# A change to a kernel

A Trainium2 kernel in Tile. Each change is traced through the code before it is run; then its result is given, and at the end why.

## The inputs

From the reference program:

~~~python
D_MODEL = 1024
BATCH = 1
SEQ = 2048
DEPTH = 1
GRID_W = 64
CTX_LEN = 256
D_HYENA = 512
D_GLA = D_MODEL - D_HYENA
GLA_HEADS = 4
GLA_DK = D_GLA // 2
GLA_DV = D_GLA
GLA_HEAD_DK = GLA_DK // GLA_HEADS
GLA_HEAD_DV = GLA_DV // GLA_HEADS
GATE_RANK = 16
GATE_NORMALIZER = 16.0
GLA_CHUNK = 64
SHORT_CONV = 3
FILTER_EMB = 33
FILTER_BANDS = (FILTER_EMB - 1) // 2
FILTER_HIDDEN = 64
FAST_DECAY_PCT = 0.3
SLOW_DECAY_PCT = 1.5
DECAY_TARGET = 1e-2
D_FF = 4 * D_MODEL
EPS = 1e-6
PROJ_WIDTHS = (3 * D_HYENA, GLA_DK, GLA_DK, GLA_DV, GLA_DV, GATE_RANK, GATE_RANK)
PROJ_SPLITS = tuple(int(s) for s in np.cumsum(PROJ_WIDTHS)[:-1])
N_IN = sum(PROJ_WIDTHS)
kernel_name = 'hybrid_hyena_gla_prefix_dit'
_drawn_inputs = setup_inputs
def setup_inputs(seed: int = 0) -> dict:
    key = jax.random.key(seed)
    ks = jax.random.split(key, 29)
    D = D_MODEL
    L = DEPTH
    def nrm(i, shape, scale):
        return scale * jax.random.normal(ks[i], shape, jnp.float32)
    return {
        'x': nrm(0, (BATCH, SEQ, D), 1.0),
        'c': nrm(1, (BATCH, D), 1.0),
        'ctx': nrm(2, (BATCH, CTX_LEN, D), 1.0),
        'c_ctx': nrm(3, (D,), 1.0),
        'w_ada': nrm(4, (L, D, 6 * D), 0.5 * D ** -0.5),
        'b_ada': nrm(5, (L, 6 * D), 0.02),
        'norm_mix': 1.0 + nrm(6, (L, D), 0.05),
        'norm_mlp': 1.0 + nrm(7, (L, D), 0.05),
        'w_in': nrm(8, (L, D, N_IN), D ** -0.5),
        'conv_w': nrm(9, (L, SHORT_CONV, 3 * D_HYENA), SHORT_CONV ** -0.5),
        'conv_b': nrm(10, (L, 3 * D_HYENA), 0.02),
        'filt_w1': nrm(11, (L, FILTER_EMB, FILTER_HIDDEN), FILTER_EMB ** -0.5),
        'filt_b1': nrm(12, (L, FILTER_HIDDEN), 0.1),
        'filt_w2': nrm(13, (L, FILTER_HIDDEN, FILTER_HIDDEN), FILTER_HIDDEN ** -0.5),
        'filt_b2': nrm(14, (L, FILTER_HIDDEN), 0.1),
        'filt_w3': nrm(15, (L, FILTER_HIDDEN, FILTER_HIDDEN), FILTER_HIDDEN ** -0.5),
        'filt_b3': nrm(16, (L, FILTER_HIDDEN), 0.1),
        'filt_freq': 1.0 + nrm(17, (L, FILTER_HIDDEN), 0.1),
        'filt_wout': nrm(18, (L, FILTER_HIDDEN, 2 * D_HYENA), FILTER_HIDDEN ** -0.5),
        'hyena_bias': nrm(19, (L, D_HYENA), 0.5),
        'gk_w_fwd': nrm(20, (L, GATE_RANK, GLA_DK), GATE_RANK ** -0.5),
        'gk_b_fwd': nrm(21, (L, GLA_DK), 0.1),
        'gk_w_bwd': nrm(22, (L, GATE_RANK, GLA_DK), GATE_RANK ** -0.5),
        'gk_b_bwd': nrm(23, (L, GLA_DK), 0.1),
        'gla_norm': 1.0 + nrm(24, (L, GLA_HEAD_DV), 0.05),
        'w_out': nrm(25, (L, D, D), D ** -0.5),
        'w_mlp1': nrm(26, (L, D, D_FF), D ** -0.5),
        'w_mlp2': nrm(27, (L, D_FF, D), D_FF ** -0.5),
        'norm_final': 1.0 + nrm(28, (D,), 0.05),
    }
def setup_inputs(seed=0):
    import zlib
    import numpy as np
    out = dict(_drawn_inputs(seed))
    spreads = {}
    factors = {'ctx': 6.812,
     'c_ctx': 8.0,
     'conv_b': 3.144,
     'gk_w_fwd': 3.499,
     'gk_b_fwd': 8.0,
     'gk_w_bwd': 3.904,
     'gk_b_bwd': 8.0,
     'gla_norm': 8.0,
     'norm_mlp': 3.457}
    for name, (base, spread) in spreads.items():
        noise = np.random.default_rng([zlib.crc32(name.encode()), seed]).standard_normal(out[name].shape)
        drawn = base * np.exp(spread * noise) if base else spread * noise
        out[name] = __import__('jax').numpy.asarray(drawn.astype(out[name].dtype))
    for name, factor in factors.items():
        out[name] = (out[name] * factor).astype(out[name].dtype)
    return out
~~~

## The kernel

This version passes the check below. Parts that the changes do not touch are left out, as marked.

~~~python
import math
from contextlib import ExitStack
from itertools import islice
import numpy as np
import concourse.bass as bass
from concourse import mybir
from concourse._compat import with_exitstack
F32 = mybir.dt.float32
F32R = mybir.dt.float32r
I32 = mybir.dt.int32
AF = mybir.ActivationFunctionType
ALU = mybir.AluOpType
PSUM = bass.MemoryType.PSUM
DRAM = bass.MemoryType.DRAM
P = 128
D = 1024
T = 2048
TC = 256
KD = D // P
DH = 512
NH = 4
FF = 4096
L = 4096
# ... lines 24 to 29 left out
def constants():
    f4 = np.float32
    c = {}
    c["ident"] = np.eye(P, dtype=f4)
    t = np.linspace(0.0, 1.0, T, dtype=f4)
    w = (f4(2.0 * math.pi) * np.arange(T, dtype=f4) / f4(T)).astype(f4)
    fr = np.linspace(1e-4, 15, 16, dtype=f4)
    ang = (w[:, None] * fr[None, :]).astype(f4)
    z = np.concatenate([t[:, None], np.cos(ang), -np.sin(ang)], axis=1).astype(f4)
    m = np.minimum(T - np.arange(T), T - 1)
    c["zt"] = np.ascontiguousarray(np.concatenate([z.T, z[m].T], axis=0))
# ... lines 41 to 44 left out
    tk = np.concatenate([t[32 * j + r], t[np.minimum(T - (32 * j + r), T - 1)]], axis=0)
# ... lines 46 to 51 left out
    kr = np.stack([np.arange(32), np.where(np.arange(32) == 0, 32, np.arange(32) + 32)], axis=1).reshape(64)
# ... lines 53 to 55 left out
    c["dft_k"] = ka.reshape(128, 128).astype(f4)
# ... lines 57 to 59 left out
    c["dft_u"] = ua.reshape(128, 256).astype(f4)
# ... lines 61 to 63 left out
    for k in range(1, 32):
        th = 2 * np.pi * np.outer(n2, k + 64 * np.arange(64)) / L
        co, si = np.cos(th), np.sin(th)
# ... lines 67 to 70 left out
        ib[k, :64, :64] = co.T
        ib[k, 64:, :64] = -si.T
        ib[k, :64, 64:] = si.T
        ib[k, 64:, 64:] = co.T
    for i in range(63):
        h = 0 if i < 31 else 64
        f = 64 * (i + 1) if i < 31 else 32 + 64 * (i - 31)
        th = 2 * np.pi * n2 * f / L
        fb[0, h:h + 64, i] = np.cos(th)
        fb[0, h:h + 64, 64 + i] = -np.sin(th)
        ib[0, i, h:h + 64] = 2 * np.cos(th)
        ib[0, 64 + i, h:h + 64] = -2 * np.sin(th)
# ... lines 83 to 95 left out
    c["dft_y"] = ia.reshape(128, 64).astype(f4)
    mf = np.ones((P, 512), f4)
    mf[:, 0::64] = 0.0
    c["reset"] = mf
    s = (np.arange(P) % 64)[:, None, None]
    q = np.arange(64)[None, None, :]
    af = np.broadcast_to((s <= q), (P, 8, 64)).reshape(P, 512)
    ab = np.broadcast_to((s >= q), (P, 8, 64)).reshape(P, 512)
    c["attm"] = np.ascontiguousarray(np.stack([af, ab], axis=1).astype(np.int32))
    return c
SILC, B_ADA, NMIX, NMLP, CONVW, CONVB, HB, GKB, FLT, TKC, IDC, NPRM = (
    0, 16, 64, 72, 80, 116, 128, 132, 136, 140, 172, 300)
def layout(x):
# ... lines 109 to 113 left out
    col = lambda v: v.reshape(-1, P).T
    prm = np.zeros((P, NPRM), f4)
    for at, v in ((SILC, x["c"]), (SILC + 8, x["c_ctx"]), (B_ADA, x["b_ada"]), (NMIX, x["norm_mix"]),
# ... lines 117 to 119 left out
        prm[:, at:at + v.shape[1]] = v
    for i, nm in enumerate(("filt_b1", "filt_b2", "filt_b3", "filt_freq")):
        prm[:64, FLT + i] = prm[64:, FLT + i] = x[nm][0]
    prm[:, TKC:TKC + 32] = c["tk"]
    prm[:, IDC:IDC + P] = c["ident"]
    o["prm"] = prm
    fpk = np.zeros((P, 1536), f4)
    for i, nm in enumerate(("filt_w1", "filt_w2", "filt_w3")):
        w = x[nm][0]
        n = w.shape[0]
        fpk[0:n, i * P:i * P + 64] = w
        fpk[n:2 * n, i * P + 64:(i + 1) * P] = w
    fpk[:64, 384:896] = x["filt_wout"][0][:, :DH]
    fpk[64:, 384:896] = x["filt_wout"][0][:, DH:]
    fpk[:, 896:1024] = c["dft_k"]
    fpk[:, 1024:1536] = c["negdelta"]
    o["fpk"] = fpk
    gw = np.zeros((P, 2, 256), f4)
    for i in range(4):
        gw[32 * i:32 * i + 16, 0] = x["gk_w_fwd"][0]
        gw[32 * i + 16:32 * i + 32, 1] = x["gk_w_bwd"][0]
    o["gw"] = gw
    blk = lambda w: np.ascontiguousarray(w.reshape(-1, P, w.shape[1]).transpose(1, 0, 2))
    wa = x["w_ada"][0]
    o["wada1"] = np.stack([blk(wa[:, i * 256:(i + 1) * 256]) for i in range(8)])
    o["wada2"] = np.stack([blk(wa[:, 2 * D + i * P:2 * D + (i + 1) * P]) for i in range(32)])
    wi = x["w_in"][0]
    o["wi_vg"] = np.stack([blk(wi[:, 2048 + i * 264:2048 + (i + 1) * 264]) for i in range(4)])
    two = lambda a, b: np.concatenate([blk(wi[:, a:a + P]), blk(wi[:, b:b + P])], axis=2)
# ... lines 149 to 158 stand in the diff
W = dict(filt=14.0, n0=0.74, ms=4, m0=0.3, mpe=5, ma=1.6, mb=0.1, ctx=70.0, kern=80.0, c_norm=0.5, c_gap=5.0,
         c_proj=2.7, c_gate=1.0, k_gen=1.0, k_turn=0.86, k_gap=1.51, conv=80.0, u=1.0, k=1.0, y=1.0, att=127.0,
         start=0.03, pd=0.9, scan=1.5, wts=3.4, outs=3.18, back=0.78, sq=2, wo=5.53, end=8.98, warm=14)
def staged(n, *stages, w=1.0):
    m = len(stages)
    for t in range(n + m - 1):
        for k in range(m):
            if stages[k] and 0 <= t - k < n:
                stages[k](t - k)
        yield w
def run(*streams):
    live = [[e[0], e[1], e[2] if len(e) > 2 else 0.0] for e in streams]
    while live:
        s = min(live, key=lambda e: e[2])
        try:
            s[2] += next(s[0]) / s[1]
        except StopIteration:
            live.remove(s)
@with_exitstack
def hybrid_block(ctx: ExitStack, tc, a, out, dbg=None):
    nc = tc.nc
    dma = nc.sync.dma_start
    mm = nc.tensor.matmul
    tr = nc.tensor.transpose
    act = nc.scalar.activation
    dve = nc.vector
    gps = nc.gpsimd
    def probe(name, ap):
        if dbg is not None and name in dbg:
            dma(dbg[name], ap)
    def mm3(ps, lh, ll, rh, rl, first, last):
        mm(ps, lh, rh, start=first, stop=False)
        mm(ps, lh, rl, start=False, stop=False)
        mm(ps, ll, rh, start=False, stop=last)
    def split(hi, lo, src):
        nc.scalar.copy(hi, src)
        dve.tensor_sub(lo, src, hi.bitcast(F32))
    dr = ctx.enter_context(tc.tile_pool(name="dram", bufs=1, space=DRAM))
    d_s = dr.tile([32, 128, DH], F32, name="d_s")
    d_s0 = dr.tile([1, DH], F32, name="d_s0")
    d_q = dr.tile([2, 256, T], F32, name="d_q")
    d_ki = dr.tile([2, 256, T], F32, name="d_ki")
    d_kt = dr.tile([NH, P, 16, 2, 64], F32, name="d_kt")
    d_dec = dr.tile([2, 256, 32], F32, name="d_dec")
    d_v = dr.tile([T, 512], F32, name="d_v")
    d_og = dr.tile([T, 512], F32, name="d_og")
    d_u = dr.tile([DH, T], F32, name="d_u")
# ... lines 206 to 212 stand in the diff
    def sb(name, side="left", stack=ctx):
        return stack.enter_context(tc.tile_pool(name=name, bufs=1, side=side, reuse_waits="tile"))
    cp = sb("const")
    prm = cp.tile([P, NPRM], F32, name="prm")
    dma(prm[:], a["prm"])
    ident = prm[:, IDC:IDC + P]
    mhalf = cp.tile([P, 8], F32, name="mhalf")
    gps.memset(mhalf[:], -0.5)
    ones = cp.tile([P, P], F32, name="ones")
    gps.memset(ones[:], 1.0)
    sil = cp.tile([P, 16], F32, name="sil")
    mod = cp.tile([P, 16, 2], F32, name="mod")
    scl = cp.tile([P, 2, 8], F32, name="scl")
    mod2 = cp.tile([P, 32], F32, name="mod2")
    scl2 = cp.tile([P, 8], F32, name="scl2")
    normc = cp.tile([P, 4], F32, name="normc")
    s0 = cp.tile([P, NH, P], F32, name="s0")
    ua = cp.tile([P, 256], F32, name="ua")
    iy = cp.tile([P, 64], F32, name="iy")
    def rstd_of(pool, ss, n, scale, tag):
        v = pool.tile([P, n], F32, tag=tag, bufs=4, name=tag)
        gps.tensor_scalar(v[:], ss, scale, EPS, op0=ALU.mult, op1=ALU.add)
        gps.tensor_tensor(v[:], v[:], mhalf[:, 0:n], op=ALU.pow)
        return v
    e1 = ctx.enter_context(ExitStack())
    wp = sb("wp", stack=e1)
    sp = sb("sp", stack=e1)
    hpa = sb("hta", stack=e1)
    def ht_block(pool):
        return [pool.tile([P, KD, 512], F32R, tag=t, bufs=1, name=t) for t in ("hth", "htl")]
    def load_w(src):
        n = src.shape[-1]
        hi = wp.tile([P, KD, 264], F32R, tag="whi", bufs=2, name="whi")
        lo = wp.tile([P, KD, 264], F32R, tag="wlo", bufs=2, name="wlo")
        for h in range(2):
            raw = wp.tile([P, 4, 264], F32, tag="raw", bufs=1, name="raw")
            ks = slice(4 * h, 4 * h + 4)
            dma(raw[:, :, 0:n], src[:, ks, :])
            split(hi[:, ks, 0:n], lo[:, ks, 0:n], raw[:, :, 0:n])
        return hi, lo
    gw = wp.tile([P, 2, 256], F32, name="gw")
    def gate_chain(pool, d, j, z, n, mask):
# ... lines 255 to 257 left out
        act(t1[:, 0:n], z, AF.Abs, bias=b)
        act(t1[:, 0:n], t1[:, 0:n], AF.Exp, scale=-1.0)
        act(t1[:, 0:n], t1[:, 0:n], AF.Ln, bias=1.0)
        dve.tensor_scalar(lg[:, 0:n], z, b, 0.0, op0=ALU.add, op1=ALU.min)
        gps.tensor_sub(lg[:, 0:n], lg[:, 0:n], t1[:, 0:n])
        st = 1 if d == 0 else -1
        dve.tensor_tensor_scan(t1[:, 0:n][:, ::st], mask, lg[:, 0:n][:, ::st], 0.0, op0=ALU.mult, op1=ALU.add)
# ... lines 265 to 267 left out
    def norm_in(src, nt, junk):
        xs = []
        for i in range(nt):
            xt = sp.tile([P, D], F32, tag="xt", bufs=4, name="xt")
            dma(xt[:], src[i * P:(i + 1) * P, :])
            ss = sp.tile([P, 1], F32, tag="ss", bufs=4, name="ss")
            act(junk, xt[:], AF.Square, accum_out=ss[:])
            rs = rstd_of(sp, ss[:], 1, 1.0 / D, "rs")
            dve.tensor_scalar(xt[:], xt[:], rs[:], None, op0=ALU.mult)
            xs.append(xt)
        return xs
    def norm_out(xs, hi, lo, s):
        n = len(xs) * P
        for k in range(KD):
            pp = pt("xp")
            for i, xt in enumerate(xs):
                tr(pp[:, i * P:(i + 1) * P], xt[:, k * P:(k + 1) * P], ident)
            tt = sp.tile([P, 512], F32, tag="tt", bufs=2, name="tt")
            act(tt[:, 0:n], pp[:, 0:n], AF.Identity, bias=mod[:, k, s:s + 1], scale=scl[:, s, k:k + 1])
            dve.tensor_copy(hi[:, k, 0:n], tt[:, 0:n])
            dve.tensor_sub(lo[:, k, 0:n], tt[:, 0:n], hi[:, k, 0:n].bitcast(F32))
            yield W["c_norm"]
    def flat(t):
        return t[:].rearrange("p k n -> p (k n)")[:, 0:D]
    act(sil[:], prm[:, SILC:SILC + 16], AF.Silu)
    with ExitStack() as ek:
        xp = sb("xp", stack=ek)
        kp = sb("kp", side="right", stack=ek)
        g = kp.tile([P, T], F32, name="g")
        fpk = kp.tile([P, 1536], F32, name="fpk")
        dma(fpk[:, 0:384], a["fpk"][:, 0:384])
        wo, ka, nd = fpk[:, 384:896], fpk[:, 896:1024], fpk[:, 1024:1536]
        sqa = kp.tile([P, 512], F32, name="sqa")
        def kt_(tag, name):
            return kp.tile([P, DH], F32, tag=tag, bufs=2, name=name)
        zrow = kp.tile([1, 256], F32, name="zrow")
        gps.memset(zrow[:], 0.0)
        fb = kp.tile([P, 4], F32, name="fb")
        dve.tensor_scalar(fb[:, 3:4], prm[:, FLT + 3:FLT + 4], 1.0 / TWO_PI, None, op0=ALU.mult)
        dve.tensor_scalar(fb[:, 0:3], prm[:, FLT:FLT + 3], fb[:, 3:4], None, op0=ALU.mult)
        first_in, fs = {}, {}
        warm = pt("warm")
        for i in range(W["warm"]):
            mm(warm[:, 0:P], ones[:], ones[:], start=True, stop=True)
        def load_zt():
            zt = kp.tile([66, T], F32, tag="za0", bufs=1, name="zt")
            for i in range(4):
                sl = slice(i * 512, (i + 1) * 512)
                dma(zt[:, sl], a["zt"][:, sl])
                first_in[i] = zt[:, sl]
        def f1(t):
            l, i = divmod(t, 4)
            pp = pt("pf")
            mm(pp[:], fpk[0:66 if l == 0 else P, l * P:(l + 1) * P], first_in[i], start=True, stop=True)
            ar = kt_(("ka", "kb")[t % 2], "ar")
            act(ar[:], pp[:], AF.Identity, bias=fb[:, l:l + 1], scale=fb[:, 3:4])
            fs[t] = ar
        def f2(t):
            ar = fs[t]
            nn = kt_(("kc", "kd")[t % 2], "nn")
            dve.tensor_scalar(nn[:], ar[:], MAGIC, None, op0=ALU.add)
            dve.scalar_tensor_tensor(nn[:], nn[:], -MAGIC, ar[:], op0=ALU.add, op1=ALU.subtract)
            fs[t] = nn
        def f3(t):
            l, i = divmod(t, 4)
            nn = fs.pop(t)
            first_in[i] = nn[:] if l < 2 else g[:, i * 512:(i + 1) * 512]
            act(first_in[i], nn[:], AF.Sin, scale=-2.0 * PI_LO)
        pmt = pt("pmt")
        def load_ada(j, tag):
            wt = wp.tile([P, KD, 264], F32R, tag=tag, bufs=2, name="wada")
            wf = wt[:].rearrange("p k n -> p (k n)").bitcast(F32)[:, 0:2048].rearrange("p (k n) -> p k n", k=KD)
# ... lines 340 to 342 left out
        def mod_pe(js):
            for j in js:
                wf = load_ada(j, "whi")
                pm = pt("pm")
                for k in range(KD):
                    mm(pm[0:2, 0:256], sil[:, k::8], wf[:, k, :], start=(k == 0), stop=(k == 7))
                    if k == 3:
                        yield 1.7
                mr = kp.tile([2, 256], F32, tag="mr", bufs=2, name="mr")
                nc.scalar.copy(mr[:], pm[0:2, 0:256])
                yield 1.7
                for m in range(2):
                    tr(pmt[:, 4 * j + 2 * m:4 * j + 2 * m + 2], mr[:, m * P:(m + 1) * P], ident[0:2, 0:2])
        def mod_dve(js):
            for j in js:
                wf = load_ada(j, "wlo")
                for s in range(2):
                    ac = xp.tile([P, TC], F32, tag="ke", bufs=2, name="ac")[:]
                    for k in range(KD):
                        sc = sil[:, 8 * s + k:8 * s + k + 1]
                        if k == 0:
                            dve.tensor_scalar(ac, wf[:, k, :], sc, None, op0=ALU.mult)
                        else:
                            dve.scalar_tensor_tensor(ac, wf[:, k, :], sc, ac, op0=ALU.mult, op1=ALU.add)
                        yield 0.33
                    for m in range(2):
                        o = 4 * j + 2 * m + s
                        mm(pmt[:, o:o + 1], ac[:, m * P:(m + 1) * P], ones[:, 0:1], start=True, stop=True)
# ... lines 371 to 389 left out
        def context_steps():
# ... lines 391 to 404 left out
            for g_, c0, n in ((3, 232, 32), (0, 0, 264), (1, 0, 264)):
                hi, lo = load_w(a["wi_vg"][g_][:, :, c0:c0 + n])
                for i in range(2):
                    pp = pt("pc")
                    for k in range(KD):
                        ts = slice(i * P, (i + 1) * P)
# ... lines 411 to 428 left out
            for j in range(2):
                hi, lo = load_w(a["wi_qk"][j][:, :, P:2 * P])
# ... lines 431 to 437 left out
            def c1(t):
# ... lines 439 to 470 left out
        def kernel_steps():
            for hc in range(2):
# ... lines 473 to 475 left out
                def gen(t):
# ... lines 477 to 479 left out
                    for s in range(2):
                        ss = slice(s * 256, (s + 1) * 256)
# ... lines 482 to 494 left out
                def first(t):
                    kn = st.pop(t)
                    p2 = pt("pk")
                    for i in range(2):
                        for s in range(2):
                            mm(p2[:, (2 * i + s) * P:(2 * i + s + 1) * P],
                               kn[:, s * 256 + i * P:s * 256 + (i + 1) * P], ka, start=True, stop=True)
                    for i in range(2):
                        z4 = zk[i][:].rearrange("p w (a r) -> p w a r", r=32)
                        (nc.scalar.copy if i else dve.tensor_copy)(
                            z4[:, :, :, 2 * t:2 * t + 2],
                            p2[:, i * 256:(i + 1) * 256].rearrange("p (s a w) -> p w a s", s=2, a=2))
# ... lines 507 to 538 left out
                def second(t):
                    zt, dff = st.pop(t)
                    kk = 2 * t
                    pu = pt("pu")
                    for s in range(2):
                        q = (kk + s) % 4
                        mm(pu[:, s * 256:(s + 1) * 256], dff[:, q * P:(q + 1) * P], zt[:, s * 256:(s + 1) * 256],
                           start=True, stop=True)
                    ks = kt_("kb", "ks")
                    nc.scalar.copy(ks[:], pu[:])
                    k3 = ks[:].rearrange("p (k c) -> p k c", k=2)
                    if t == 0:
                        dma(d_s0[:, cs], k3[127:128, 0, :])
                        dma(d_s[0, 127:128, cs], zrow[0:1, :])
                        dma(d_s[0, 0:127, cs], k3[0:127, 0, :])
                        dma(d_s[1, :, cs], k3[:, 1, :])
                    else:
                        dma(d_s[kk:kk + 2, :, cs].rearrange("k p c -> p k c"), k3)
# ... lines 557 to 573 left out
    def token_major(grp, w, tbs):
        c0 = 264 * grp
        hi, lo = w
# ... lines 577 to 579 left out
        for tb in tbs:
            if grp == 3:
                gs = ap.tile([P, 4, 32], F32, tag="gs", bufs=2, name="gs")
            for i in range(4):
                pp = pt("pv")
                ts = slice(i * P, (i + 1) * P)
# ... lines 586 to 605 left out
    def mod_block(j):
        ac = ap.tile([P, P], F32, tag="mac", bufs=2, name="mac")
# ... lines 608 to 623 left out
    def gates(tbs):
        log_tables()
        steps = [(j, tb) for j in range(2) for tb in tbs]
        ws, es = {}, {}
        def chain(t):
            j, tb = steps[t]
# ... lines 630 to 649 left out
        def main(t):
            j, tb = steps[t]
# ... lines 652 to 664 left out
        def turn(t):
            j, tb = steps[t]
# ... lines 667 to 686 left out
    def hyena_in(i, tbs):
        xvh, xvl = load_w(a["wi_xv"][i])
        x0h, x0l = load_w(a["wi_x0"][i])
        for tb in tbs:
            cv = []
            for h_, l_, c0, ct in ((xvh, xvl, 0, 4 + i), (xvh, xvl, P, 8 + i), (x0h, x0l, 0, i)):
                ps = pt("ph")
# ... lines 694 to 714 left out
    def load_u(ct):
        uc = pre.tile([P, T], F32, tag="uc", bufs=2, name="uc")
        dma(uc[:], d_u[ct * P:(ct + 1) * P, :])
        return uc
# ... lines 719 to 721 left out
    for half in range(2):
        t0, t1 = tbs = (2 * half, 2 * half + 1)
# ... lines 724 to 755 left out
    def conv_steps():
        for hc in range(2):
            cs = slice(hc * 256, (hc + 1) * 256)
            za, st = [], {}
            for i in range(2):
                if hc:
                    ucs[i] = load_u(2 + i)
                za.append(fp.tile([P, 64, 64], F32, tag="za", bufs=2, name="za"))
# ... lines 764 to 783 left out
            def k0(t):
# ... lines 785 to 791 left out
                for h in range(2):
                    hs = slice(h * 64, (h + 1) * 64)
# ... lines 794 to 808 left out
            def k2(t):
# ... lines 810 to 853 left out
            def y2(t):
# ... lines 855 to 859 left out
                p4 = st["p4"]
# ... lines 861 to 872 left out
    def load_wo(k):
        raw = rawp.tile([P, D], F32, tag="raw", bufs=2, name="raw")
        dma(raw[:], a["w_out"][k * P:(k + 1) * P, :])
        h_ = wop.tile([P, D], F32R, name=f"woh{k}")
        l_ = wop.tile([P, D], F32R, name=f"wol{k}")
        split(h_[:], l_[:], raw[:])
        woh.append(h_)
        wol.append(l_)
    ys = {}
    def load_y(t, a_):
# ... lines 883 to 886 left out
        split(yh[:], yl[:], yt[:])
        ys[t, a_] = (yh, yl)
    def proj_half(t, a_):
        yh, yl = ys.pop((t, a_))
        for h in range(2):
# ... lines 892 to 894 left out
            for k in range(4):
                sl = slice(h * 512, (h + 1) * 512)
                mm3(pp[:], yh[:, k, :], yl[:, k, :], woh[4 * a_ + k][:, sl], wol[4 * a_ + k][:, sl],
# ... lines 898 to 901 left out
    for i in range(2):
        for d in range(2):
            gps.memset(az[i][d][:], 0.0)
    def load_q(h):
        hr = slice(h * 64, (h + 1) * 64)
        dc = gp.tile([P, 32], F32, tag="dc", bufs=2, name="dc")
        qi = gp.tile([P, T], F32, tag="qi", bufs=2, name="qi")
        ki = gp.tile([P, T], F32, tag="ki", bufs=1, name="ki")
        for d in range(2):
            ds_ = slice(d * 64, (d + 1) * 64)
            dma(dc[ds_, :], d_dec[d, hr, :])
            dma(qi[ds_, :], d_q[d, hr, :])
            dma(ki[ds_, :], d_ki[d, hr, :])
        heads[h, "q"] = (qi, ki, dc)
    def states(h):
        kt, vv = heads[h, "kv"]
        qi, ki, dc = heads[h, "q"]
        ss = gp.tile([P, 32, P], F32, tag="ss", bufs=2, name="ss")
        gps.tensor_copy(ss[0:64, 0, :], s0[0:64, h, :])
        gps.tensor_copy(ss[64:128, 31, :], s0[64:128, h, :])
        for n8 in range(4):
            pps = [pt("pd"), pt("pd")]
            for i in range(4):
                b = n8 * 4 + i
                for c_ in range(2):
                    mm(pps[c_][:, i * P:(i + 1) * P], kt[c_ * 64:(c_ + 1) * 64, b].rearrange("p d n -> p (d n)"),
                       vv[c_ * 64:(c_ + 1) * 64, b, :], start=True, stop=True)
            for c_ in range(2):
# ... lines 930 to 932 left out
                nc.scalar.copy(ss[0:64, n + 1:n + 2 * m:2, :], p3[0:64, 0:m, :])
                m = 1 if n == 0 else 0
                nc.scalar.copy(ss[64:128, n - 1 + 2 * m:n + 6:2, :], p3[64:128, m:4, :])
                yield W["pd"]
        heads[h] = (vv, qi, ki, ss)
        for n in range(31):
            dve.scalar_tensor_tensor(ss[0:64, n + 1, :], ss[0:64, n, :], dc[0:64, n:n + 1], ss[0:64, n + 1, :],
                                     op0=ALU.mult, op1=ALU.add)
            m = 31 - n
            dve.scalar_tensor_tensor(ss[64:128, m - 1, :], ss[64:128, m, :], dc[64:128, m:m + 1],
                                     ss[64:128, m - 1, :], op0=ALU.mult, op1=ALU.add)
            if n % 4 == 3:
                yield W["scan"]
    def weights(h, b8):
        vv, qi, ki, ss = heads[h]
        pa = [pt("pa"), pt("pa")]
        for b in range(8):
            for c_ in range(2):
                t0 = (b8 * 8 + b) * P + c_ * 64
                for d in range(2):
                    mm(pa[d][c_ * 64:(c_ + 1) * 64, b * 64:(b + 1) * 64],
                       ki[d * 64:(d + 1) * 64, t0:t0 + 64], qi[d * 64:(d + 1) * 64, t0:t0 + 64],
# ... lines 955 to 957 left out
        at = gp.tile([P, 512], F32, tag="at", bufs=2, name="at")
        gps.tensor_add(at[:], az[b8][0][:], az[b8][1][:])
        heads[h, b8] = at
    def outputs(h, q):
        vv, qi, ki, ss = heads[h]
        at = heads[h, q // 2]
# ... lines 964 to 969 left out
        for i in range(4):
            for c_ in range(2):
                ar = at[c_ * 64:(c_ + 1) * 64, ((q % 2) * 4 + i) * 64:((q % 2) * 4 + i + 1) * 64]
                mm(o_(i, c_), ar, vv[c_ * 64:(c_ + 1) * 64, b0 + i, :], start=(i == 0), stop=False)
        for i in range(4):
            b = b0 + i
            for c_ in range(2):
                mm(o_(i, c_), qi[:, b * P + c_ * 64:b * P + (c_ + 1) * 64], ss[:, 2 * b + c_, :],
                   start=False, stop=(i == 3))
        oq = gp.tile([P, 512], F32, tag="oq", bufs=2, name="oq")
        act(oq[:], po[:], AF.Square)
        ms = gp.tile([P, 4], F32, tag="ms", bufs=2, name="ms")
        dve.tensor_reduce(ms[:], oq[:].rearrange("p (b e) -> p b e", b=4), axis=mybir.AxisListType.X, op=ALU.add)
        rs = rstd_of(gp, ms[:], 4, 1.0 / P, "grs")
        for i in range(4):
            dve.scalar_tensor_tensor(oq[:, i * P:(i + 1) * P], po[:, i * P:(i + 1) * P], rs[:, i:i + 1],
                                     og[:, i, :], op0=ALU.mult, op1=ALU.mult)
        heads[h, "o", q] = oq
    def back(h, q):
        oq = heads.pop((h, "o", q))
        pp = pt("pp")
        for i in range(4):
            tr(pp[:, i * P:(i + 1) * P], oq[:, i * P:(i + 1) * P], ident)
        yg = gp.tile([P, 512], F32, tag="yg", bufs=2, name="yg")
        nc.scalar.copy(yg[:], pp[:])
        dma(d_yt[DH + h * P:DH + (h + 1) * P, q * 512:(q + 1) * 512], yg[:])
    def attention_steps(hs):
        last = (hs[0] - 1, 3) if hs[0] else None
        if not last:
            yield from states(0)
            for q in range(2):
                weights(0, q)
                yield W["wts"]
        for h in hs:
            for q in range(4):
                if q == W["sq"] and h + 1 < NH:
                    yield from states(h + 1)
                outputs(h, q)
                yield W["outs"]
                if last:
                    back(*last)
                    yield W["back"]
                last = (h, q)
                if q == 0 and h + 1 < NH:
                    load_kv(h + 1)
                    load_q(h + 1)
                if q >= 2 and h + 1 < NH:
                    weights(h + 1, q - 2)
                    yield W["wts"]
    load_q(0)
    run((conv_steps(), W["conv"]), (attention_steps((0, 1, 2)), W["att"], W["start"]))
    ef.close()
    wop = sb("wop", side="right", stack=ew)
    yop = sb("yop", side="right", stack=ew)
    with ExitStack() as er:
        rawp = sb("rawp", side="right", stack=er)
        def load_wos():
            for k in range(KD):
                load_wo(k)
                yield 1.0
        run((load_wos(), W["wo"]), (attention_steps((3,)), W["end"]))
    for t in range(2):
        load_y(t, 0)
        proj_half(t, 0)
        if t == 0:
            back(3, 3)
# ... lines 1036 to 1126 stand in the diff
            if t > 1:
                load_y(t, 0)
            load_y(t, 1)
            xt = op.tile([P, D], F32, tag="xt", bufs=2, name="xt")
            dma(xt[:], a["x"][t0:t0 + P, :])
            if t > 1:
                proj_half(t, 0)
# ... lines 1134 to 1140 stand in the diff
            gps.tensor_add(x1[:], x1[:], xt[:])
            dma(d_x1[t0:t0 + P, :], x1[:])
            ss = op.tile([P, 1], F32, tag="ss", bufs=2, name="ss")
            act(xt[:], x1[:], AF.Square, accum_out=ss[:])
            rs = rstd_of(op, ss[:], 1, 1.0 / D, "ors")
            dve.tensor_scalar(x1[:], x1[:], rs[:], None, op0=ALU.mult)
            xs[t] = x1
        pend = []
        def h2_step(n=1):
# ... lines 1150 to 1216 stand in the diff
    from concourse.bass_utils import run_bass_kernel_spmd as _run
    nc = _bacc.Bacc("TRN2", target_bir_lowering=False, num_devices=1)
    arrays, args = {}, {}
    for name, v in layout(inputs).items():
        arrays[f"in_{name}_dram"] = v
        args[name] = nc.dram_tensor(f"in_{name}_dram", v.shape, mybir.dt.from_np(v.dtype), kind="ExternalInput").ap()
    o = nc.dram_tensor("out_0_dram", (1, T, D), F32, kind="ExternalOutput").ap()
    with _tile.TileContext(nc) as tc:
        hybrid_block(tc, args, o[0])
    r = _run(nc, [arrays], core_ids=[0])
    return r.results[0]["out_0_dram"]
~~~

## The check

Each version is built for the chip and then run in the instruction-level simulator with its race detector on. The run must end, and the outputs must be finite and agree with the reference within bounds. A version can fail by a data race, a semaphore race, a deadlock, NaN or inf, wrong values, a read of memory that it has not written, or a refusal by the build. The simulator fills memory that was never written with NaN and refuses most reads of bytes that still belong to an earlier tile. Tile gives a tile its slot at its first write; tiles of one tag take their slots in the order in which the code first writes them, while other ready work may be reordered; a deadlock over slots is found when the kernel is built.

## Change 1, to the kernel above

~~~diff
--- before.py
+++ after.py
@@ -149,10 +149,10 @@
     o["wi_qk"] = np.stack([two(1536 + i * P, 1792 + i * P) for i in range(2)])
     o["wi_xv"] = np.stack([two(512 + i * P, 1024 + i * P) for i in range(4)])
     o["wi_x0"] = np.stack([blk(wi[:, i * P:(i + 1) * P]) for i in range(4)])
-    o["w1"] = np.stack([blk(x["w_mlp1"][0][:, i * P:(i + 1) * P]) for i in range(32)])
-    w2 = x["w_mlp2"][0]
-    o["w2"] = np.stack([np.stack([blk(w2[f * 512:(f + 1) * 512, i * 256:(i + 1) * 256]) for i in range(4)])
-                        for f in range(8)])
+    w1 = x["w_mlp1"][0].reshape(2, 4, P, 16, 2, P)
+    o["w1"] = np.stack([np.stack([w1[l, :, :, n, i].transpose(1, 0, 2).reshape(P, 512)
+                                  for i, l in ((0, 0), (0, 1), (1, 1), (1, 0))], axis=1) for n in range(16)])
+    o["w2"] = x["w_mlp2"][0].reshape(32, P, D)
     for n in ("zt", "dft_u", "dft_f", "dft_i", "dft_y", "reset", "attm"):
         o[n] = c[n]
     return {k: np.ascontiguousarray(v) for k, v in o.items()}
@@ -206,7 +206,8 @@
     d_x0 = dr.tile([DH, T], F32, name="d_x0")
     d_yt = dr.tile([D, T], F32, name="d_yt")
     d_x1 = dr.tile([T, D], F32, name="d_x1")
-    d_h2 = dr.tile([D, T], F32, name="d_h2")
+    d_h2 = dr.tile([2, 4, P, 4, 512], F32, name="d_h2")
+    d_m = dr.tile([32, P, T], F32, name="d_m")
     psp = ctx.enter_context(tc.tile_pool(name="psp", bufs=8, space=PSUM))
     def pt(name="ps"):
         return psp.tile([P, 512], F32, tag="ps", bufs=8, name=name)
@@ -1036,91 +1037,58 @@
     probe("yt", d_yt[:])
     eg.close()
     em = ctx.enter_context(ExitStack())
-    hp = sb("hp", stack=em)
-    mqs = [sb("mqa", stack=em)]
-    chunks = [0]
-    def load_m(src):
-        n = chunks[0]
-        chunks[0] += 1
-        mq, b = (mqs[0], 1) if n % 4 == 0 else (mqs[1], 3)
-        raw = mq.tile([P, 1024], F32, tag="raw", bufs=b, name="raw")
-        hi = mq.tile([P, 1024], F32R, tag="whi", bufs=b, name="whi")
-        lo = mq.tile([P, 1024], F32R, tag="wlo", bufs=b, name="wlo")
-        dma(raw[:], src)
-        split(hi[:], lo[:], raw[:])
+    wm = sb("wm", stack=em)
+    rp = [sb("rp0", stack=em)]
+    bp = [sb("bp0", stack=em)]
+    nraw = [0]
+    bops = {}
+    def raw_tile():
+        pool = rp[nraw[0] % len(rp)]
+        nraw[0] += 1
+        return pool.tile([P, 7, 512], F32, tag="raw", bufs=1, name="raw")
+    PR = {1: (0, 0), 2: (1, 1), 3: (6, 2), 4: (2, 6), 5: (4, 4), 6: (5, 5), 7: (3, 3)}
+    ORDER = (1, 2, 6, 5, 7, 4, 3)
+    def fill_raw(tb, kp, eng):
+        r = raw_tile()
+        dma(r[:, 0:4, :], d_h2[tb, kp])
+        eng.tensor_sub(r[:, 4, :], r[:, 3, :], r[:, 0, :])
+        eng.tensor_sub(r[:, 5, :], r[:, 2, :], r[:, 4, :])
+        eng.tensor_sub(r[:, 6, :], r[:, 1, :], r[:, 5, :])
+        eng.tensor_sub(r[:, 3, :], r[:, 2, :], r[:, 3, :])
+        return r
+    def fill_split(kp, r):
+        pool = bp[0] if kp == 0 else bp[1]
+        hi = pool.tile([P, 7, 512], F32R, tag=f"bh{kp}", bufs=1, name="bh")
+        lo = pool.tile([P, 7, 512], F32R, tag=f"bl{kp}", bufs=1, name="bl")
+        for m in ORDER:
+            j = PR[m][1]
+            split(hi[:, j, :], lo[:, j, :], r[:, j, :])
+        bops[kp] = (hi, lo)
+    def w_raw(n):
+        r = raw_tile()
+        dma(r[:, 0:4, :], a["w1"][n])
+        gps.tensor_tensor(r[:, 4, :], r[:, 3, :], r[:, 2, :], op=ALU.add)
+        gps.tensor_sub(r[:, 5, :], r[:, 4, :], r[:, 0, :])
+        gps.tensor_sub(r[:, 3, :], r[:, 0, :], r[:, 3, :])
+        gps.tensor_sub(r[:, 6, :], r[:, 1, :], r[:, 5, :])
+        return r
+    def w_split(r, m):
+        j = PR[m][0]
+        hi = wm.tile([P, 512], F32R, tag=f"wh{j}", bufs=1, name="wh")
+        lo = wm.tile([P, 512], F32R, tag=f"wl{j}", bufs=1, name="wl")
+        split(hi[:], lo[:], r[:, j, :])
         return hi, lo
-    hh = [[hp.tile([P, 1024], F32R, tag=t, bufs=8, name=t) for t in ("h2h", "h2l")] for k in range(KD)]
-    def big(name):
-        return mf.tile([P, D], F32, tag="t4", bufs=3, name=name)
-    def final_steps(tb, acc, i):
-        t0 = tb * 1024 + i * P
-        x2, sq = ((hp.tile([P, D], F32R, tag=t, bufs=8, name="x2")[:].bitcast(F32) for t in ("h2h", "h2l")) if tb
-                  else (big("x2")[:], big("sq")[:]))
-        dma(x2, d_x1[t0:t0 + P, :])
-        yield 0.0
-        ss = mf.tile([P, 4], F32, tag="ss", bufs=2, name="ss")
-        for h in range(2):
-            hs = slice(h * 512, (h + 1) * 512)
-            pp = pt()
-            for k in range(4):
-                tr(pp[:, k * P:(k + 1) * P], acc[:, h * 4 + k, i * P:(i + 1) * P], ident)
-            dve.tensor_add(x2[:, hs], x2[:, hs], pp[:])
-            act(sq[:, hs], x2[:, hs], AF.Square, accum_out=ss[:, h:h + 1])
-            yield 1.0
-        gps.tensor_add(ss[:, 2:3], ss[:, 0:1], ss[:, 1:2])
-        rs = rstd_of(mf, ss[:, 2:3], 1, 1.0 / D, "mrs")
-        dve.scalar_tensor_tensor(x2, x2, rs[:], nf[:], op0=ALU.mult, op1=ALU.mult)
-        dma(out[t0:t0 + P, :], x2)
-    def final(tb, acc, i):
-        run((final_steps(tb, acc, i), 1.0))
-    def load_h(tb):
-        for k in range(KD):
-            hr = big("hr")
-            dma(hr[:], d_h2[k * P:(k + 1) * P, tb * 1024:(tb + 1) * 1024])
-            hh[k] = [hp.tile([P, 1024], F32R, tag=t, bufs=8, name=t) for t in ("h2h", "h2l")]
-            split(hh[k][0][:], hh[k][1][:], hr[:])
-    uu = []
-    def first(f, w, after):
-        wh, wl = (t[:].rearrange("p (k n) -> p k n", k=KD) for t in w)
-        h_ = mp.tile([P, 1024], F32R, tag="uh", bufs=4, name="uh")
-        l_ = mp.tile([P, 1024], F32R, tag="ul", bufs=4, name="ul")
-        for th in range(2):
-            sl = slice(th * 512, (th + 1) * 512)
-            pp = pt()
-            for k in range(KD):
-                mm3(pp[:], wh[:, k, :], wl[:, k, :], hh[k][0][:, sl], hh[k][1][:, sl], k == 0, k == KD - 1)
-            rr = mp.tile([P, 512], F32, tag="rr", bufs=2, name="rr")
-            act(rr[:], pp[:], AF.Relu)
-            act(rr[:], rr[:], AF.Square)
-            dve.tensor_copy(h_[:, sl], rr[:])
-            dve.tensor_sub(l_[:, sl], rr[:], h_[:, sl].bitcast(F32))
-            after(2 * f + th)
-        uu.append((h_, l_))
-    def second(acc, fg, k, w, dd, sl):
-        wh, wl = (t[:].rearrange("p (k n) -> p k n", k=4) for t in w)
-        n = sl.stop - sl.start
-        pp = pt()
-        fs = slice(dd * P, (dd + 1) * P)
-        for f in range(4):
-            mm3(pp[:, 0:n], wh[:, f, fs], wl[:, f, fs], uu[f][0][:, sl], uu[f][1][:, sl], f == 0, f == 3)
-        g2 = mod2[:, 24 + k:25 + k]
-        if fg == 0:
-            dve.tensor_scalar(acc[:, k, sl], pp[:, 0:n], g2, None, op0=ALU.mult)
-        else:
-            dve.scalar_tensor_tensor(acc[:, k, sl], pp[:, 0:n], g2, acc[:, k, sl], op0=ALU.mult, op1=ALU.add)
-    def w1_chunk(n):
-        return load_m(a["w1"][n].rearrange("p k n -> p (k n)"))
     with ExitStack() as eo:
         op = sb("op", stack=eo)
         g1b = op.tile([P, D], F32, name="g1b")
-        def gate_rows():
+        def gate_rows(dst, pool, c0, tag):
             for h in range(2):
                 pp = pt()
                 for k in range(4):
-                    dg = op.tile([P, 256], F32, tag="tt", bufs=4, name="dg")[:, 0:P]
-                    dve.tensor_scalar(dg, ident, mod2[:, 4 * h + k:4 * h + k + 1], None, op0=ALU.mult)
+                    dg = pool.tile([P, P], F32, tag=tag, bufs=2, name="dg")[:]
+                    dve.tensor_scalar(dg, ident, mod2[:, c0 + 4 * h + k:c0 + 4 * h + k + 1], None, op0=ALU.mult)
                     mm(pp[:, k * P:(k + 1) * P], ones[:], dg, start=True, stop=True)
-                dve.tensor_copy(g1b[:, h * 512:(h + 1) * 512], pp[:])
+                dve.tensor_copy(dst[:, h * 512:(h + 1) * 512], pp[:])
         xs = {}
         def proj(t):
             t0 = t * P
@@ -1134,7 +1102,7 @@
             h2_step()
             proj_half(t, 1)
             if t == 0:
-                gate_rows()
+                gate_rows(g1b, op, 0, "tt")
             x1 = op.tile([P, D], F32, tag="x1", bufs=5, name="x1")
             for h in range(2):
                 dve.tensor_mul(x1[:, h * 512:(h + 1) * 512], ys.pop((t, "p", h))[:], g1b[:, h * 512:(h + 1) * 512])
@@ -1150,67 +1118,215 @@
             while n and pend:
                 h2_out(*pend.pop(0))
                 n -= 1
-        def h2_out(t, k2):
-            ts = slice((t - 1) * P, (t + 1) * P)
+        def h2_out(t, kp):
+            tb, p = divmod(t // 2, 4)
             pp = pt()
-            for k in (2 * k2, 2 * k2 + 1):
-                o = (k % 2) * 256
-                for i in range(2):
-                    tr(pp[:, o + i * P:o + (i + 1) * P], xs[t - 1 + i][:, k * P:(k + 1) * P], ident)
-                tt = op.tile([P, 256], F32, tag="tt", bufs=4, name="tt")
-                act(tt[:], pp[:, o:o + 256], AF.Identity, bias=mod2[:, 8 + k:9 + k], scale=scl2[:, k:k + 1])
-                if t < 8:
-                    dve.tensor_copy(hh[k][0][:, ts], tt[:])
-                    dve.tensor_sub(hh[k][1][:, ts], tt[:], hh[k][0][:, ts].bitcast(F32))
-                else:
-                    dma(d_h2[k * P:(k + 1) * P, ts], tt[:])
+            for o, (i, k) in enumerate(((0, kp), (0, kp + 4), (1, kp + 4), (1, kp))):
+                tr(pp[:, o * P:(o + 1) * P], xs[t - 1 + i][:, k * P:(k + 1) * P], ident)
+            tt = op.tile([P, 512], F32, tag="tt", bufs=2, name="tt")
+            p4, t4 = (v[:].rearrange("p (o c) -> p o c", o=4) for v in (pp, tt))
+            for k, sl in ((kp, slice(0, 4, 3)), (kp + 4, slice(1, 3))):
+                act(t4[:, sl], p4[:, sl], AF.Identity, bias=mod2[:, 8 + k:9 + k], scale=scl2[:, k:k + 1])
+            dma(d_h2[tb, kp][:, :, p * P:(p + 1) * P], t4)
         for t in range(16):
             proj(t)
             if t > 1 and t % 2 == 0:
-                pend.extend((t - 1, k2) for k2 in range(4))
+                pend.extend((t - 1, kp) for kp in range(4))
             h2_step()
-        first_w = w1_chunk(0)
+            if t == 13:
+                fill_split(0, fill_raw(0, 0, dve))
+                r0 = w_raw(0)
+                wops = {m: w_split(r0, m) for m in ORDER}
+                raw1 = fill_raw(0, 1, dve)
         ew.close()
-        mqs.append(sb("mqb", side="right", stack=em))
-        mp = sb("mp", side="right", stack=em)
-        first(0, first_w, lambda i: (pend.extend((15, k2) for k2 in range(4 - 4 * i)), h2_step(1)))
+        bp.append(sb("bp1", side="right", stack=em))
+        pend.extend((15, kp) for kp in range(4))
         h2_step(9)
     probe("x1", d_x1[:])
-    mf = sb("mf", stack=em)
+    rp.append(sb("rp1", stack=em))
+    us = sb("us", stack=em)
+    def prod(ps, w, m, kp, start, stop):
+        hi, lo = w[m]
+        bh, bl = bops[kp]
+        j = PR[m][1]
+        sl = slice(kp * P, (kp + 1) * P)
+        for i, (x_, y_) in enumerate(((hi, bh), (hi, bl), (lo, bh))):
+            mm(ps[:], x_[:, sl], y_[:, j, :], start=start and i == 0, stop=stop and i == 2, skip_group_check=True)
+    def full(ps, w, m, start):
+        for kp in range(4):
+            prod(ps, w, m, kp, start and kp == 0, kp == 3)
+    def keep(ps, tag):
+        t = us.tile([P, 512], F32, tag=tag, bufs=2, name=tag)
+        nc.scalar.copy(t[:], ps[:])
+        return t
+    def put(n, tb, i, j, src, add=None):
+        c = us.tile([P, 512], F32, tag="c", bufs=6, name="c")
+        if add is None:
+            act(c[:], src[:], AF.Relu)
+        else:
+            dve.tensor_add(c[:], src[:], add[:])
+            act(c[:], c[:], AF.Relu)
+        act(c[:], c[:], AF.Square)
+        dma(d_m[2 * n + i, :, tb * 1024 + j * 512:tb * 1024 + (j + 1) * 512], c[:])
+    def unit_first(w, n, tb):
+        ps = {m: pt() for m in ORDER}
+        for kp in range(4):
+            if kp:
+                if kp == 1:
+                    fill_split(1, raws.pop(0))
+                else:
+                    fill_split(kp, fill_raw(tb, kp, gps))
+            for m in ORDER:
+                prod(ps[m], w, m, kp, kp == 0, kp == 3)
+        p1 = keep(ps[1], "p1")
+        put(n, tb, 0, 0, ps[2], p1)
+        u2 = us.tile([P, 512], F32, tag="u2", bufs=2, name="u2")
+        dve.tensor_add(u2[:], ps[6][:], p1[:])
+        u3 = us.tile([P, 512], F32, tag="u3", bufs=2, name="u3")
+        dve.tensor_add(u3[:], ps[7][:], u2[:])
+        put(n, tb, 1, 1, ps[5], u3)
+        put(n, tb, 1, 0, ps[4], u3)
+        p5 = keep(ps[5], "p1")
+        dve.tensor_add(u2[:], ps[3][:], u2[:])
+        put(n, tb, 0, 1, u2, p5)
+    raws = [raw1]
+    rw = {}
+    for tb in range(2):
+        late = None
+        for n in range(16):
+            last = n == 15
+            if n == 0:
+                if tb:
+                    fill_split(0, raws.pop(0))
+                    raws.append(fill_raw(tb, 1, gps))
+                unit_first(wops, n, tb)
+                rw[1] = w_raw(1)
+                wops = {m: w_split(rw[1], m) for m in ORDER}
+                continue
+            w, nxt = wops, {}
+            x, y = pt(), pt()
+            if n < 15:
+                rw[n + 1] = w_raw(n + 1)
+            elif tb == 0:
+                rw[16] = w_raw(0)
+            r, rn = rw[n], rw[n + 1] if n < 15 or tb == 0 else None
+            full(x, w, 1, True)
+            p1 = keep(x, "p1")
+            if rn is not None:
+                nxt[1] = w_split(rn, 1)
+            if late:
+                late[0]()
+            if n > 1:
+                w[4] = w_split(r, 4)
+            z = pt()
+            full(z, w, 2, True)
+            put(n, tb, 0, 0, z, p1)
+            if rn is not None:
+                nxt[2] = w_split(rn, 2)
+            if late:
+                late[1]()
+            if n > 1:
+                w[3] = w_split(r, 3)
+            full(x, w, 6, False)
+            u2 = keep(x, "u2")
+            if rn is not None:
+                nxt[6] = w_split(rn, 6)
+            full(y, w, 5, True)
+            if rn is not None:
+                nxt[5] = w_split(rn, 5)
+            full(x, w, 7, False)
+            u3 = keep(x, "u3")
+            put(n, tb, 1, 1, y, u3)
+            if rn is not None:
+                nxt[7] = w_split(rn, 7)
+            def late4(n=n, x=x, w=w, tb=tb):
+                full(x, w, 4, False)
+                put(n, tb, 1, 0, x)
+            def late3(n=n, y=y, w=w, u2=u2, tb=tb):
+                full(y, w, 3, False)
+                put(n, tb, 0, 1, y, u2)
+            late = (late4, late3)
+            wops = nxt
+        late[0]()
+        late[1]()
+        if tb == 0:
+            wops[4], wops[3] = w_split(rw[16], 4), w_split(rw[16], 3)
+            raws.append(fill_raw(1, 0, gps))
+    em.close()
+    mf = sb("mf")
+    w2s, us_ = {}, {}
+    def load_w2(g, kb):
+        raw = mf.tile([P, D], F32, tag="raw", bufs=2, name="raw")
+        dma(raw[:], a["w2"][4 * g + kb])
+        hi = mf.tile([P, D], F32R, tag=f"w2h{kb}", bufs=2, name="w2h")
+        lo = mf.tile([P, D], F32R, tag=f"w2l{kb}", bufs=2, name="w2l")
+        split(hi[:], lo[:], raw[:])
+        w2s[g, kb] = (hi, lo)
+    def load_u(g, b):
+        raw = mf.tile([P, 4, 512], F32, tag="ur", bufs=2, name="ur")
+        dma(raw[:], d_m[4 * g:4 * g + 4, :, b * 512:(b + 1) * 512].rearrange("k p t -> p k t"))
+        us_[g, b] = raw
+    def split_u(g, b, kbs):
+        raw = us_[g, b]
+        if kbs[0] == 0:
+            us_[g, b, "s"] = [mf.tile([P, 4, 512], F32R, tag=t, bufs=2, name=t) for t in ("uh", "ul")]
+        hi, lo = us_[g, b, "s"]
+        for kb in kbs:
+            split(hi[:, kb, :], lo[:, kb, :], raw[:, kb, :])
+    gs = [(g, b) for g in range(8) for b in range(4)]
+    for kb in range(4):
+        load_w2(0, kb)
+        if kb == 0:
+            load_u(0, 0)
+        split_u(0, 0, (kb,))
+    load_u(0, 1)
+    acc = mf.tile([P, 16, D], F32, name="acc")
     nf = mf.tile([P, D], F32, name="nf")
     dma(nf[:], a["norm_final"].partition_broadcast(P))
-    done = None
-    for tb in range(2):
-        for fg in range(8):
-            if tb + fg:
-                uu.clear()
-            for f in range(len(uu), 4):
-                first(f, w1_chunk(4 * fg + f), lambda i: final(0, done, i) if tb and fg == 0 else None)
-            if fg == 7 and tb == 0:
-                load_h(1)
-            if fg == 0:
-                acc = mf.tile([P, KD, 1024], F32, tag="acc", bufs=1, name="acc")
-            w2 = lambda d2: load_m(a["w2"][fg, d2].rearrange("p k n -> p (k n)"))
-            if tb == 1 and fg == 7:
-                ws = [w2(d2) for d2 in range(4)]
-                ends = [final_steps(tb, acc, i) for i in range(8)]
-                for g in ends:
-                    next(g)
-                for c0, c1 in ((0, 512), (512, 768), (768, 1024)):
-                    tiles = ends[c0 // P:c1 // P]
-                    for k in range(KD):
-                        second(acc, fg, k, ws[k // 2], k % 2, slice(c0, c1))
-                        if k == 5 and c1 == 1024:
-                            for g in tiles:
-                                next(g)
-                    run(*((g, 1.0) for g in tiles))
-            else:
-                for d2 in range(4):
-                    w = w2(d2)
-                    for dd in range(2):
-                        for c0, c1 in ((0, 512), (512, 1024)):
-                            second(acc, fg, 2 * d2 + dd, w, dd, slice(c0, c1))
-        done = acc
+    g2b = mf.tile([P, D], F32, name="g2b")
+    gate_rows(g2b, mf, 24, "x2")
+    for at, (g, b) in enumerate(gs):
+        if at + 2 < len(gs):
+            load_u(*gs[at + 2])
+        uh, ul = us_.pop((g, b, "s"))
+        us_.pop((g, b))
+        for p in range(4):
+            if at + 1 < len(gs):
+                split_u(*gs[at + 1], (p,))
+            if p == 1 and g < 7:
+                load_w2(g + 1, b)
+            tb, j = divmod(b, 2)
+            tile = tb * 8 + 2 * p + j
+            ts = slice(p * P, (p + 1) * P)
+            if g >= 6:
+                x2 = mf.tile([P, D], F32, tag="x2", bufs=2, name="x2")
+                if g == 6:
+                    dma(x2[:], d_x1[tile * P:(tile + 1) * P, :])
+            if g == 7:
+                ss = mf.tile([P, 4], F32, tag="ss", bufs=2, name="ss")
+            for h in range(2):
+                hs = slice(h * 512, (h + 1) * 512)
+                pp = pt()
+                for kb in range(4):
+                    wh, wl = w2s[g, kb]
+                    mm3(pp[:], uh[:, kb, ts], ul[:, kb, ts], wh[:, hs], wl[:, hs], kb == 0, kb == 3)
+                ac = acc[:, tile, hs]
+                if g == 0:
+                    dve.tensor_copy(ac, pp[:])
+                elif g < 7:
+                    dve.tensor_add(ac, ac, pp[:])
+                else:
+                    dve.tensor_mul(x2[:, hs], pp[:], g2b[:, hs])
+                    (dve if at == 31 and p == 3 else gps).tensor_add(x2[:, hs], x2[:, hs], ac)
+                    act(ac, x2[:, hs], AF.Square, accum_out=ss[:, h:h + 1])
+            if g == 6:
+                dve.tensor_mul(acc[:, tile, :], acc[:, tile, :], g2b[:])
+                gps.tensor_add(acc[:, tile, :], acc[:, tile, :], x2[:])
+            elif g == 7:
+                gps.tensor_add(ss[:, 2:3], ss[:, 0:1], ss[:, 1:2])
+                rs = rstd_of(mf, ss[:, 2:3], 1, 1.0 / D, "mrs")
+                dve.scalar_tensor_tensor(x2[:], x2[:], rs[:], nf[:], op0=ALU.mult, op1=ALU.mult)
+                dma(out[tile * P:(tile + 1) * P, :], x2[:])
 def kernel(**inputs):
     import concourse.bacc as _bacc
     import concourse.tile as _tile
~~~

### Trace

1. Hunks in order.
 - Host layout: `w1` becomes [16,P,4,512] and `w2` becomes [32,P,D].
 - DRAM: `d_h2` becomes [2,4,P,4,512]; `d_m` [32,P,T] is new.
 - Pools `wm`, `rp0`, `bp0` and the helpers `fill_raw`, `fill_split`, `w_raw`, `w_split` replace `hp`/`mqa`/`load_m`/`first`/`second`; `gate_rows` takes arguments and allocates under the caller's tag.
 - `h2_out` writes four blocks per k pair to `d_h2`; t==13 prefetches; `bp1` opens on the right.
 - A seven-product first layer (`unit_first`, `late4`, `late3`) uses pools `rp1`, `us` and 8 `ps` banks.
 - `em.close()`, then pool `mf` runs the second layer, with `acc` [P,16,D] and tags `x2`, `ur`, `uh`, `ul`, `w2h*`, `w2l*`, `raw`.

2. Weight blocks. `reshape(2, 4, P, 16, 2, P)` indexes (l, kp, p, n, i, c), so the (i,l) stack puts A00, A01, A11, A10 at 0..3. `w_raw` gives r4 = A10+A11 = S1, r5 = S1-A00 = S2, r3 = A00-A10 = S3, r6 = A01-S2 = S4. r3 is overwritten after its read for r4, and r6 reads r5, which is already final. All inputs are SBUF fp32, legal for GpSimd.

3. Token blocks. `((0, kp), (0, kp + 4), (1, kp + 4), (1, kp))` puts B00, B10, B11, B01 at 0..3. `fill_raw`: r4 = B01-B00 = T1, r5 = B11-T1 = T2, r6 = B10-T2 = -T4, r3 = B11-B01 = T3. Is the reversed sign of r6 compensated? `PR[4] = (2, 6)` yields -P4, and `late4` adds it: C10 = U3-P4 is what is needed. The other pairs are A00·B00, A01·B10, S4·B11, S1·T1, S2·T2, S3·T3, which are Winograd's products.

4. Sums. In the steady loop x is P1, then +P6 = U2 (kept), +P7 = U3 (kept), then -P4 = C10. y is P5, put with u3 as C11; then +P3, put with u2 as C01. z+p1 is C00. In `unit_first`, u2 = P6+P1, u3 = P7+u2, C11 = P5+u3, C10 = ps4+u3, C01 = P3+u2+p5. All four quadrants match. Relu before Square is kept in both branches of `put`.

5. Does continuing x after `stop` lose its partial sum? `prod` passes `start=start and i==0`, so products 6, 7 and 4 into x have no start. The Trainium skill (PSUM) says a matmul without `first_mm` adds where the bit is set, and that VectorE/ScalarE do not alter the bits; in this kernel only another start in that bank clears them. `keep` reads between accumulations are dependencies tracked on the same tile. Closed by `full(x, w, 6, False)`.

6. Token order. `divmod(t // 2, 4)` on odd t gives tb and p; i is the tile's parity. The last layer uses `tile = tb * 8 + 2 * p + j`, and b*512 = tb*1024+j*512 matches the column offset in `put`. Feature block 2n+i matches `reshape(32, P, D)`. The strided act `slice(0, 4, 3)` covers blocks 0 and 3 (k=kp), and `slice(1, 3)` covers 1 and 2 (kp+4).

7. Is `d_h2[0,0]` complete before t==13? Pair (7,kp) is queued at t=8. `h2_step` pops one in the loop at t=8, two at t=9, and the fourth in proj(10). So tb 0 is wholly written before the fill. At t=14 pair (13,kp) is queued: one pop, then two at t=15, leaving one. Adding four of pair 15, `h2_step(9)` drains five. The `x1` slots (5) at t=10 hold 6..9 and the new 10; tile 5 is finished. No cycle.

8. Raw slots, bufs=1 each. With one pool: #0 = fill(0,0), #1 = w_raw(0), #2 = fill(0,1). #0 and #1 are fully split before their successor. With two pools: #3 → rp1 (kp 2), #4 → rp0 (kp 3, after `raw1` was split at kp 1), #5 = w_raw(1) → rp1, #6 = w_raw(2) → rp0 at n=1. n=2: #7 → rp1, and rw[1] was wholly split at n=0. n=3: #8 → rp0 needs rw[2]; its last read is `w[3] = w_split(r, 3)` at n=2, earlier in code. n=15, tb=0: rw[16] = #20 → rp0, and rw[14] was finished at n=14. fill(1,0) = #21 → rp1 after rw[15]; fill(1,1) = #22 → rp0 after rw[16]'s splits of 4 and 3. No successor precedes a predecessor's last read.

9. Weight operands, bufs=1. `nxt[1]` writes wh0 after product 1 of the present n. `w[4]` writes wh2 only after `late[0]()` used the old one; `w[3]` likewise after `late[1]()`. At n=1 all seven exist, so the skipped `if n > 1` leaves no missing key. After tb 0, `wops[4], wops[3]` are filled after both late calls. `late4` binds the dict that receives w[4] in its own iteration. `bops` tags are rewritten for tb=1 only after the late products.

10. PSUM slots: `unit_first` holds 7 of 8. The steady loop holds at most old x, y plus new x, z and then y. `u2` (bufs 2) survives one iteration, and the next u2 is written after `late[1]`. No cycle.

11. Space. const is 5,536 bytes. First-layer phase: wm 28,672 + rp0 14,336 + bp0 28,672 + rp1 14,336 + us 24,576 + bp1 86,016 + const = 202,144. With `op` still open (37,056, no rp1 or us): about 200,300. In the proj phase the left side is 6,144 smaller than before. Second layer: raw 8,192, w2 65,536, ur 16,384, uh/ul 32,768, acc 65,536, nf and g2b 8,192, x2 8,192, ss and mrs 192, const 5,536: 210,528. The Trainium skill (SBUF) gives 224-16 = 208 KiB = 212,992. 2,464 bytes are left, provided no left-out line adds a const tile.

12. Second layer slots. `load_u(gs[at+2])` takes the ur slot of gs[at], whose last split was in the previous trip (or the preamble). The uh/ul written at trip `at` replace those of at-1, whose matmuls precede. `load_w2(g + 1, b)` replaces g-1. The four b values load all four kb before g+1 begins.

13. Arithmetic of the end: after g=6, acc = acc·g2b + x1. At g=7 x2 = pp·g2b + ac, then the square overwrites ac after the add, which is a tracked WAR. `ss` columns 0, 1 and 2 are written before use. GpSimd touches only SBUF; each DVE op has at most one PSUM input. `gate_rows(g2b, mf, 24, "x2")` uses the gate columns that `second` used; a smaller tile under one tag is sized to the maximum. `d_x1` holds x1 before normalization, as the DMA precedes the in-place scale.

14. Pools: `em.close()` unwinds us, rp1, bp1, bp0, rp0, wm, last in first out on each side. Rebinding `load_u` and `g` comes after the earlier closures ran. The removed helpers have no printed caller left.

15. No fault found. The riskiest access is the continued accumulation in x and y across iterations, closed by separate banks and `start=False`. The remaining doubts are the 2,464-byte margin and whether the builder accepts `skip_group_check`. The forecast is a pass.

Verdict before the run: it passes the check (chance of passing: 85 in 100).

### Result

The version passed the check. It also gave the right result on a Trainium2 chip.

## Why change 1 passed

A near version was refused by the build:

~~~text
ValueError: Not enough space for pool "rp1" with 14 kb per partition, max_allocated=0 in MemoryType.SB. There was 12.25 kb per partition left
  Pool allocated at kernel.py:215
  line 1341, in kernel: hybrid_block(tc, args, o[0])
~~~

From that version to this one:

~~~diff
--- before.py
+++ after.py
@@ -1082,9 +1082,9 @@
         op = sb("op", stack=eo)
         g1b = op.tile([P, D], F32, name="g1b")
-        def gate_rows(dst, pool, c0):
+        def gate_rows(dst, pool, c0, tag):
             for h in range(2):
                 pp = pt()
                 for k in range(4):
-                    dg = pool.tile([P, 512], F32, tag="tt", bufs=2, name="dg")[:, 0:P]
+                    dg = pool.tile([P, P], F32, tag=tag, bufs=2, name="dg")[:]
                     dve.tensor_scalar(dg, ident, mod2[:, c0 + 4 * h + k:c0 + 4 * h + k + 1], None, op0=ALU.mult)
                     mm(pp[:, k * P:(k + 1) * P], ones[:], dg, start=True, stop=True)
@@ -1103,5 +1103,5 @@
             proj_half(t, 1)
             if t == 0:
-                gate_rows(g1b, op, 0)
+                gate_rows(g1b, op, 0, "tt")
             x1 = op.tile([P, D], F32, tag="x1", bufs=5, name="x1")
             for h in range(2):
@@ -1141,8 +1141,8 @@
         ew.close()
         bp.append(sb("bp1", side="right", stack=em))
-        rp.append(sb("rp1", side="right", stack=em))
         pend.extend((15, kp) for kp in range(4))
         h2_step(9)
     probe("x1", d_x1[:])
+    rp.append(sb("rp1", stack=em))
     us = sb("us", stack=em)
     def prod(ps, w, m, kp, start, stop):
@@ -1255,7 +1255,4 @@
     em.close()
     mf = sb("mf")
-    acc = mf.tile([P, 16, D], F32, name="acc")
-    nf = mf.tile([P, D], F32, name="nf")
-    g2b = mf.tile([P, D], F32, name="g2b")
     w2s, us_ = {}, {}
     def load_w2(g, kb):
@@ -1284,6 +1281,9 @@
         split_u(0, 0, (kb,))
     load_u(0, 1)
+    acc = mf.tile([P, 16, D], F32, name="acc")
+    nf = mf.tile([P, D], F32, name="nf")
     dma(nf[:], a["norm_final"].partition_broadcast(P))
-    gate_rows(g2b, mf, 24)
+    g2b = mf.tile([P, D], F32, name="g2b")
+    gate_rows(g2b, mf, 24, "x2")
     for at, (g, b) in enumerate(gs):
         if at + 2 < len(gs):
~~~

SBUF space is where it could most easily have broken. The version keeps `op` and `rp1` from being open together: `rp.append(sb("rp1", stack=em))` now stands after the `with ExitStack() as eo` block.

The near version opened `rp1` on the right inside that block. Open then were const 5,536, `wm` 28,672, `rp0` 14,336, `bp0` 28,672, `op` 37,056 and `bp1` 86,016 bytes, together 200,288. The Trainium skill's 208 KiB (212,992) leaves 12,704. The message says 12.25 kb (12,544), so 160 bytes go to something the printed lines do not show. Either figure is below the 14,336 that `rp1` needs. The message names the pool; the rule is its free space.

After `op` closes, the first layer with `rp1` and `us` totals 202,144 by the printed tiles.

The same near version gave `gate_rows` its own tag "tt" of [P, 512] inside `mf`, two buffers, 4,096 bytes. Added to the 210,528 of the passing `mf` phase that makes 214,624, over the limit too (not run, since the build stopped at `rp1`). `gate_rows(g2b, mf, 24, "x2")` reuses existing slots instead.

Arithmetic and slots hold as well: `full(x, w, 6, False)` continues the sum without a new start in its bank.

The trace in hindsight. Step 11 decided it: it counted the `op` phase without `rp1` or `us` (200,288 bytes exactly) and the later phases separately. The seven products, the raw-slot numbers #0 to #22, the `h2_step` counts and the byte totals all recount as stated. Step 11's 2,464 bytes rested on left-out lines adding no const tile. The near version's message shows 160 bytes less than that accounting gives, so the margin is likely nearer 2,304. The pass settles both doubts of step 15: `mf` fits, and `skip_group_check` is accepted.

To carry over. When a change opens or moves SBUF pools, add the bytes of every pool open at each opening, including any enclosing `with` block not yet closed, and count extra tags a shared helper creates in each pool it is given.
